# A change to a kernel

A Trainium2 kernel in raw Bass. Each change is traced through the code before it is run; then its result is given, and at the end why.

## The inputs

From the reference program:

~~~python
D_MODEL = 1024
BATCH = 1
SEQ = 512
DEPTH = 1
DEC_BATCH = 8
DEC_SEQ = 1
PAST_LEN = 4096
PAGE_SIZE = 128
A_WIDTH = D_MODEL
A_GROUPS = 8
A_GROUP_DIM = A_WIDTH // A_GROUPS
A_CHUNK = 128
B_DK = 128
B_DV = 128
B_HEADS = D_MODEL // B_DV
B_QK = B_HEADS * B_DK
B_V = B_HEADS * B_DV
C_QKV = 2 * B_QK + B_V
B_CONV = 4
B_CHUNK = 64
N_MEM = 256
M_HEADS = 4
M_HEAD_DIM = D_MODEL // M_HEADS
M_Q = M_HEADS * M_HEAD_DIM
N_GROUPS = 4
EXP_PER_GROUP = 8
N_EXPERTS = N_GROUPS * EXP_PER_GROUP
TOP_K = 2
D_EXPERT = 512
EPS = 1e-6
PROJ_SIZES = (A_WIDTH, A_WIDTH, C_QKV, B_V, B_HEADS, B_HEADS, M_Q, 3 * D_MODEL)
PROJ_WIDTH = 2 * A_WIDTH + C_QKV + B_V + 2 * B_HEADS + M_Q + 3 * D_MODEL
kernel_name = 'hybrid_gmlp_gdn_memxattn_hiermoe_step'
F32 = jnp.float32
~~~

The reference program's inputs, by name, type and shape:

~~~text
x_prompt: float32 [1, 512, 1024]
x_sample: float32 [8, 1, 1024]
mem_prompt: float32 [1, 256, 1024]
cache_mem_k: float32 [1, 8, 256, 4, 256]
cache_mem_v: float32 [1, 8, 256, 4, 256]
state_gdn: float32 [1, 8, 8, 128, 128]
state_conv: float32 [1, 8, 3, 3072]
norm_mix: float32 [1, 1024]
w_in: float32 [1, 1024, 10256]
b_gate: float32 [1, 3072]
w_s: float32 [1, 8, 128, 128]
b_s: float32 [1, 8, 128]
norm_a_v: float32 [1, 1024]
w_conv: float32 [1, 4, 3072]
a_log: float32 [1, 8]
dt_bias: float32 [1, 8]
norm_gdn_out: float32 [1, 128]
norm_mem: float32 [1, 1024]
w_mem_kv: float32 [1, 1024, 2048]
w_o: float32 [1, 1024, 1024]
norm_ffn: float32 [1, 1024]
w_router_group: float32 [1, 1024, 4]
b_router_group: float32 [1, 4]
w_router_expert: float32 [1, 1024, 32]
b_router_expert: float32 [1, 32]
w_exp_gate: float32 [1, 4, 8, 1024, 512]
w_exp_up: float32 [1, 4, 8, 1024, 512]
w_exp_down: float32 [1, 4, 8, 512, 1024]
norm_final: float32 [1024]
~~~

## The kernel

This version passes the check below. Parts that the changes do not touch are left out, as marked.

~~~python
from contextlib import ExitStack
import numpy as np
import concourse.bass as bass
from concourse import mybir
F32 = mybir.dt.float32
F32R = mybir.dt.float32r
BF16 = mybir.dt.bfloat16
I32 = mybir.dt.int32
ALU = mybir.AluOpType
ACT = mybir.ActivationFunctionType
AX = mybir.AxisListType
D = 1024
SEQ = 512
NS = 8
T = SEQ + NS
HALF = T // 2
KD = D // 128
NM = 256
NH = 8
MH = 4
CH = 128
NCH = SEQ // CH
BLK = 256
NG, EPG = 4, 8
NE = NG * EPG
DE = 512
CAP = 64
TT, NT = 104, 5
EPS = 1e-6
NPAIR = NE // 2
SC = 2 * KD
BLOCKS = [("av", 4), ("au", 4), ("mk", 4), ("mv", 4), ("ga", 4), ("qm", 4), ("gb", 4), ("z", 4),
          ("gc", 4), ("qkv", 12), ("wo", 4)]
BLOCK_KIND = [name for name, n in BLOCKS for _ in range(n)]
FIRST_BLOCK = {name: BLOCK_KIND.index(name) for name, _ in BLOCKS}
NBLK = len(BLOCK_KIND)
WO_BLOCK = FIRST_BLOCK["wo"]
WO_TILE = 2 * WO_BLOCK
QKV_TILE = 2 * FIRST_BLOCK["qkv"]
CONST = {}
# ... lines 41 to 47 stand in the diff
NCONST = _at
PARAM = {}
# ... lines 50 to 56 left out
def make_constants():
    c = np.zeros((128, NCONST), np.float32)
    p, f = np.arange(128)[:, None], np.arange(128)[None, :]
    def put(name, value):
        a, b = CONST[name]
        c[:, a:b] = value
# ... lines 63 to 69 left out
    put("merge", np.concatenate([below(s) for s in (2, 4, 8, 16, 32, 64)], axis=1))
    put("slots", np.arange(CAP))
    put("rounds", CAP * np.arange(1, 9))
# ... lines 73 to 78 stand in the diff
    return c
def make_schedule():
    after = {}
    def put(j, *events):
        after.setdefault(j, []).extend(events)
# ... lines 84 to 136 left out
def build_step(nc, a, o):
    ctx = ExitStack()
    with ctx:
        def sem(name):
            return ctx.enter_context(nc.semaphore(name))
# ... lines 142 to 151 left out
        def place(name, shape, region, off=0, dt=F32):
            return nc.alloc_sbuf_tensor_at(name, shape, dt, offset=base + 4 * (words[region] + off))
        def fixed(name, shape, dt=F32):
# ... lines 155 to 160 left out
        consts = fixed("consts", [128, NCONST])
        params = fixed("params", [128, NPARAM])
        rstd = fixed("rstd", [128, T])
# ... lines 164 to 180 left out
        n_rounds = fixed("n_rounds", [1, 8], I32)
        def const(name, rows=128):
            x, y = CONST[name]
            return consts[0:rows, x:y]
        def param(name, i=None, n=1):
            x, y = PARAM[name]
            return params[:, x:y] if i is None else params[:, x + i:x + i + n]
# ... lines 188 to 208 left out
        x1 = place("x1", [128, KD, T], "M")
# ... lines 210 to 212 left out
        h2 = place("h2", [128, KD, T], "ZG")
        ht_h = place("ht_h", [128, KD, T], "HT", 0, F32R)
# ... lines 215 to 225 stand in the diff
        xpad = [place(f"xpad{i}", [128, 528], "CQ", i * 528) for i in range(2)]
        cacc = [place(f"cacc{i}", [128, T], "CQ", 1056 + i * T) for i in range(2)]
        cvs = place("cvs", [128, 24, 4, NS], "CQ", 2112)
        cvs_sum = place("cvs_sum", [128, 24, NS], "CQ", 2880)
        s_rows = place("s_rows", [128, 2, 1024], "CQ", 0)
        s_kq = place("s_kq", [128, NS, 32], "MKV", 3336)
        s_sv = place("s_sv", [128, 2, NH, NS], "CQ", 2048)
# ... lines 233 to 238 stand in the diff
        ext = place("ext", [128, 24, 4, NS], "MKV", 1024)
        convp = place("convp", [128, 24, 3], "MKV", 1792)
# ... lines 241 to 250 left out
        k_tok = place("k_tok", [NS, NH, 128], "RAW")
        u_tok = place("u_tok", [NS, NH, 128], "RAW", 1024)
        u_diag = [place(f"u_diag{i}", [NS, NS, 128], "RAW", 2048 + 1024 * i) for i in range(2)]
# ... lines 254 to 260 stand in the diff
        moe_at = [0]
        def moe_buf(name, shape, dt=F32):
            t = place(name, shape, "MKV", 864 + moe_at[0], dt)
            moe_at[0] += (int(np.prod(shape[1:])) // (2 if dt == BF16 else 1) + 7) // 8 * 8
            assert moe_at[0] <= 4096 - 864
            return t
# ... lines 267 to 271 left out
        oh2 = moe_buf("oh2", [TT, NT, EPG])
        w8 = moe_buf("w8", [TT, NT, EPG])
        prod32 = moe_buf("prod32", [TT, NT, NG, EPG])
        comb = moe_buf("comb", [TT, NT, NE])
# ... lines 276 to 282 stand in the diff
        zoff = [0]
        def moe_z(name, shape, dt=F32):
            t = place(name, shape, "ZG", zoff[0], dt)
# ... lines 286 to 302 stand in the diff
                for h in range(2)]
        const_in = sem("const_in")
# ... lines 305 to 308 left out
        tile_mm = sem("tile_mm")
        psum_free = [sem(f"psum_free{i}") for i in range(3)]
        tile_act = sem("tile_act")
        sq_ready, rstd_ready = sem("sq_ready"), sem("rstd_ready")
# ... lines 313 to 321 left out
        out_mem, out_av, out_conv, out_st, out_y = (sem(n) for n in
# ... lines 323 to 337 left out
        delta_act = [sem(f"delta_act{i}") for i in range(2)]
        st_zero = sem("st_zero")
# ... lines 340 to 360 stand in the diff
        act_chain = sem("act_chain")
        block = ctx.enter_context(nc.Block())
# ... lines 363 to 373 left out
        def _(sp):
# ... lines 375 to 379 left out
            def load_kv(n):
                if n >= 4:
                    sp.wait_ge(kv_used, n - 3)
                src = a["cache_k"][n] if n < NS else a["cache_v"][n - NS]
                sp.dma_start(kv_ring[:, n % 4, :], src).then_inc(kv_loaded[n % 4], 16)
            def pair(w, e, n):
                return a[w][bass.ds(e, n)].rearrange("o p (k n) -> p o k n", o=n, n=DE if w != "w_down" else D)
            def load_pair(e, used=None):
                if used is not None:
                    sp.wait_ge(gate_mm, used)
# ... lines 390 to 410 left out
            for ev in SCHEDULE:
# ... lines 412 to 443 left out
                elif ev[0] == "conv_s":
# ... lines 445 to 448 left out
                    sp.wait_ge(tile_mm, WO_TILE)
# ... lines 450 to 474 left out
            sp.wait_ge(rounds_set, 1)
            rounds = sp.value_load(n_rounds[0:1, 0:1], min_val=1, max_val=9)
            with sp.If(rounds > 1):
# ... lines 478 to 487 stand in the diff
            sp.wait_ge(out_conv, 32)
            sp.wait_ge(out_s0, 16)
        @block.tensor
        def _(pe):
            mm = nc.tensor.matmul
# ... lines 493 to 496 left out
            def sum_rows(out, src, ready, base_count, n, start=0):
                for k in range(KD):
                    pe.wait_ge(ready, base_count + k + 1)
                    for hf in range(2):
                        w = n // 2
                        last = mm(out[:, hf, 0:w], const("ones"), src[:, k, hf * w:(hf + 1) * w],
                                  start=(k == 0), stop=(k == KD - 1))
                return last
            def tile(j):
# ... lines 506 to 529 left out
                cs = slice(i * 128, (i + 1) * 128)
# ... lines 531 to 551 left out
            def delta(c):
# ... lines 553 to 573 left out
                        last = nc.tensor.transpose(out[:, u, :], src(4 * hh + u, u), const("ident"))
# ... lines 575 to 660 left out
                                lambda h, u: dl[hh][10][:, u, :])
                each("wk", wk)
# ... lines 663 to 732 stand in the diff
                    cs = slice(hf * 512, (hf + 1) * 512)
                    for f in range(DE // 128):
                        last = two(pp[2][:, hf, :], act_t[:, f, :], e_down[0][:, f, cs], e_down[1][:, f, cs],
                                   f == 0, f == DE // 128 - 1)
                    last.then_inc(y_mm, 1)
            pe.wait_ge(const_in, 32)
            for ev in SCHEDULE:
# ... lines 740 to 742 left out
                elif e == "x_sumsq":
                    begin(ev)
                    sum_rows(side, x_sq, sq_ready, 0, T).then_inc(side_mm, 1)
                elif e == "m_sumsq":
                    begin(ev)
                    sum_rows(side, mem_sq, sq_ready, 8, NM).then_inc(side_mm, 1)
                elif e == "a_sumsq":
                    begin(ev)
                    sum_rows(side, a_sq, a_sq_ready, 0, T).then_inc(side_mm, 1)
# ... lines 752 to 903 left out
                elif e in ("sd_ktok", "sd_utok"):
# ... lines 905 to 907 left out
                    for h in range(NH):
                        src = s_u[:, h, :] if e == "sd_utok" else qkv[:, NH + h, SEQ:T]
# ... lines 910 to 946 left out
                elif e == "f_sum":
# ... lines 948 to 953 left out
                    if k == KD - 1:
                        last.then_inc(fin_mm, 1)
                elif e == "router":
                    pe.wait_ge(wr_split, 1)
                    pe.wait_ge(h_lo, 32)
                    narrow(pp[0][0:NG + NE], w_r_h, w_r_l, hr_h, hr_l).then_inc(router_mm, 1)
                    pe.wait_ge(lg_t_ready, 1)
                    for t in range(NT):
                        last = nc.tensor.transpose(pp[0][0:TT, 0, t * (NG + NE):(t + 1) * (NG + NE)],
                                                   lg_t[:, t * TT:(t + 1) * TT],
                                                   const("ident", NG + NE)[:, 0:NG + NE])
                    last.then_inc(logits_mm, 1)
# ... lines 966 to 972 stand in the diff
                            last = nc.tensor.transpose(
                                pp[1 + t % 3][0:TT, k // 4, (k % 4) * 128:(k % 4 + 1) * 128],
                                h2[:, k, t * TT:(t + 1) * TT], const("ident"))
                        last.then_inc(ht_mm, 1)
                elif e == "rank":
# ... lines 978 to 983 left out
                    for s in range(NT):
                        last = mm(pp[0][:, 1, 160:160 + NE], ones_b[:], hit[:, s, :],
# ... lines 986 to 1003 stand in the diff
            chain = [0]
            def link(ins):
                chain[0] += 1
                ins.then_inc(act_chain, 1)
                act.wait_ge(act_chain, chain[0])
            def split_hi(b):
                act.wait_ge(raw_loaded[b % 2], 16 * (b // 2 + 1))
                if b >= 2:
                    act.wait_ge(tile_mm, 2 * (b - 1))
                fn(w_h[b % 2][:], raw[b % 2][:], ACT.Copy).then_inc(hi_ready, 1)
            def squares(dst, src, done):
                for k in range(KD):
                    fn(dst[:, k, :], src[:, k, :], ACT.Square).then_inc(done, 1)
            def root_mean(ps, n, w):
                dst = rstd[:, 0:w].rearrange("p (a n) -> p a n", a=2)
                link(fn(dst, ps[:, :, 0:w // 2], ACT.Ln, bias=const("eps"), scale=1.0 / n))
                return fn(rstd[:, 0:w], rstd[:, 0:w], ACT.Exp, scale=-0.5)
            def tile(j):
# ... lines 1022 to 1028 left out
                if what in ("av", "au"):
                    act.wait_ge(tile_mm, j + 1)
                    dst = av if what == "av" else au
                    fn(whole(dst[:, t, :]), ps, ACT.Gelu_apprx_tanh).then_inc(psum_free[j % 3], 1)
                elif what in ("ga", "gc"):
                    act.wait_ge(tile_mm, j + 1)
# ... lines 1035 to 1059 left out
            for ev in SCHEDULE:
# ... lines 1061 to 1161 left out
                elif e == "delta":
# ... lines 1163 to 1171 left out
                    for hh in range(2):
                        wp(hh, "turn_k")
                        for step, w_, dst in (("kb", dec_kb, 5), ("kd", dec_kd, 6)):
                            for u in range(4):
                                last = fn(dl[hh][dst][:, u, :], bank[hh][0][:, u, :], ACT.Copy,
                                          scale=w_[:, c, 4 * hh + u:4 * hh + u + 1])
                            last.then_inc(delta_act[hh], 1)
                        wp(hh, "turn_v")
                        for u in range(4):
                            last = fn(dl[hh][7][:, u, :], bank[hh][1][:, u, :], ACT.Copy,
                                      scale=beta[:, c, 4 * hh + u:4 * hh + u + 1])
# ... lines 1183 to 1192 left out
                elif e == "o_sum":
# ... lines 1194 to 1203 left out
                    link(fn(orn[:].rearrange("p (a n) -> p a n", a=2), pp[0][0:16, :, 0:HALF], ACT.Ln,
                            bias=const("eps", 16), scale=1.0 / 128))
                    fn(orn[:], orn[:], ACT.Exp, scale=-0.5).then_inc(on_rows, 1)
# ... lines 1207 to 1210 left out
                elif e == "m_split":
                    for k in range(KD):
                        act.wait_ge(on_done, k + 1)
                        fn(ht_h[:, k, :], mrg[:, k, :], ACT.Copy).then_inc(h_hi, 1)
                    act.wait_ge(wr_loaded, 16)
                    fn(w_r_h[:], w_r[:], ACT.Copy).then_inc(wr_hi, 1)
                elif e == "f_sum":
                    k = ev[1]
                    act.wait_ge(x1_ready, k + 1)
                    fn(h2[:, k, :], x1[:, k, :], ACT.Square).then_inc(sq_ready, 1)
                elif e == "f_sumsq":
                    nc.scalar.preload_act_table_set("natural_log_exp_and_others")
                    act.wait_ge(fin_mm, 1)
                    root_mean(pp[3], D, T).then_inc(rstd_ready, 1)
                    for k in range(KD):
                        act.wait_ge(h_norm, 16 + k + 1)
                        fn(hr_h[:, k, :], h2[:, k, :], ACT.Copy).then_inc(h_hi, 1)
                elif e == "router":
                    act.wait_ge(router_mm, 1)
                    fn(lg_t[:].rearrange("p (a n) -> p a n", a=2), pp[0][0:NG + NE, :, 0:HALF], ACT.Copy)\
                        .then_inc(lg_t_ready, 1)
                    act.wait_ge(lg_ready, 1)
# ... lines 1233 to 1254 stand in the diff
                            for j in range(2):
# ... lines 1256 to 1280 stand in the diff
            pool.wait_ge(const_in, 32)
            for ev in SCHEDULE:
                e = ev[0]
                if e == "tile":
# ... lines 1285 to 1290 left out
                    elif what == "gc":
                        out_of_psum(pool, j)
                        tt(mrg[:, t, :], mrg[:, t, :], qc[:, t, :], ALU.add).then_inc(gc_added, 1)
# ... lines 1294 to 1309 left out
                elif e == "x_sumsq":
                    pool.wait_ge(ws_loaded, 32)
                    tt(ws_t[:], ws_t[:], const("triu").rearrange("p (o n) -> p o n", o=1)
                       .to_broadcast([128, NH, CH]), ALU.mult).then_inc(ws_masked, 1)
                elif e == "ba":
                    pool.wait_ge(wba_hi, 1)
                    tt(w_ba_l[:], w_ba[:], w_ba_h[:].bitcast(F32), ALU.subtract).then_inc(wba_split, 1)
                elif e == "sd_outer":
# ... lines 1318 to 1320 left out
                    tt(s0[:, h, :, :], s0[:, h, :, :], s_bc[:, 1, :, h:h + 1].to_broadcast([128, NS, 128]),
                       ALU.mult).then_inc(sd_dec, 1)
# ... lines 1323 to 1328 stand in the diff
            ts_ = nc.vector.tensor_scalar
            stt = nc.vector.scalar_tensor_tensor
            copy = nc.vector.tensor_copy
            chain = [0]
            def link(ins):
                chain[0] += 1
                ins.then_inc(dve_chain, 1)
                dve.wait_ge(dve_chain, chain[0])
            def weights_lo(b):
                dve.wait_ge(hi_ready, b + 1)
                tt(w_l[b % 2][:], raw[b % 2][:], w_h[b % 2][:].bitcast(F32), ALU.subtract).then_inc(lo_ready, 1)
            def normed(dst, src, gain, n, done):
                for k in range(KD):
                    stt(dst[:, k, :], src[:, k, :], param(gain, k), rstd[:, 0:n], ALU.mult, ALU.mult)\
                        .then_inc(done, 1)
# ... lines 1344 to 1352 left out
            def split_lo(lo, hi, src, at):
                for k in range(KD):
                    dve.wait_ge(h_hi, at + k + 1)
                    tt(lo[:, k, :], src[:, k, :], hi[:, k, :].bitcast(F32), ALU.subtract).then_inc(h_lo, 1)
# ... lines 1357 to 1399 left out
            for ev in SCHEDULE:
# ... lines 1401 to 1665 left out
                elif e == "router":
# ... lines 1667 to 1693 left out
                    tt(r8[:, :, 4:8, 1], gl, wide(g_top, 4), ALU.subtract).then_inc(lg_ready, 1)
# ... lines 1695 to 1705 left out
                    o4 = one4.rearrange("p t (g o) -> p t g o", o=1).to_broadcast([TT, NT, NG, EPG])
                    def over_groups(x):
                        return x[:].rearrange("p t (o x) -> p t o x", o=1).to_broadcast([TT, NT, NG, EPG])
# ... lines 1709 to 1727 stand in the diff
                             hit[:], ALU.add, ALU.mult))
                    link(ts_(rank[:, :, 0:NE], rank[:, :, 0:NE], -1.0, None, ALU.add))
                    link(ts_(rank[:, :, NE:NE + 2], rank[:, :, 0:2], -float(CAP), None, ALU.add))
                    link(nc.vector.tensor_reduce(cnt[:, 0:1], pp[0][:, 1, 160:160 + NE], AX.X, ALU.max))
# ... lines 1732 to 1796 stand in the diff
    from concourse.bass_utils import run_bass_kernel_spmd as _run
# ... lines 1798 to 1806 left out
    part = {n: w_in[:, edge[i]:edge[i + 1]] for i, n in
# ... lines 1808 to 1820 left out
        axis=1)
    def rows(w, n):
        return w.reshape(NE, n, 128, -1).transpose(0, 2, 1, 3).reshape(NE, 128, -1)
# ... lines 1824 to 1858 left out
~~~

## The check

Each version is built for the chip and then run in the instruction-level simulator with its race detector on. The run must end, and the outputs must be finite and agree with the reference within bounds. A version can fail by a data race, a semaphore race, a deadlock, NaN or inf, wrong values, a read of memory that it has not written, or a refusal by the build. The simulator fills memory that was never written with NaN and refuses most reads of bytes that still belong to an earlier tile.

## Change 1, to the kernel above

~~~diff
--- before.py
+++ after.py
@@ -41,7 +41,7 @@
 _at = 0
 for _n, _w in [("ident", 128), ("ones", 128), ("triu", 128), ("strict", 128), ("first_t", 128),
                ("merge", 6 * 128), ("slots", CAP), ("rounds", 8), ("desc4", 4), ("desc8", 8),
-               ("eps", 1),
+               ("eps", 1), ("tok_hi", NT), ("tok_lo", NT),
                ("pick", 31), ("q_scale", 1), ("q_scale_all", 1)]:
     CONST[_n] = (_at, _at + _w)
     _at += _w
@@ -73,6 +73,9 @@
     put("desc4", np.arange(4, 0, -1))
     put("desc8", np.arange(8, 0, -1))
     put("eps", EPS)
+    tok = np.arange(128)[:, None] + TT * np.arange(NT)[None, :] + 1
+    put("tok_hi", tok // 256 * 256)
+    put("tok_lo", tok % 256)
     put("pick", np.arange(31) == 15)
     put("q_scale", np.where(p < NH, -0.5 * np.log(128.0), 0.0))
     put("q_scale_all", -0.5 * np.log(128.0))
@@ -215,11 +218,9 @@
         ht_l = place("ht_l", [128, KD, T], "HT", 8 * T, F32R)
         dl = [[place(f"dl{h}_{n}", [128, 4, 128], "HT", (11 * h + n) * 512) for n in range(11)]
               for h in range(2)]
-        h2p = [place(f"h2p{i}", [TT, NT, D], "HT", i * NT * D // 2, BF16) for i in range(3)]
-        h2r = [place(f"h2r{i}", [TT, D], "HT", 3 * NT * D // 2 + i * D) for i in range(2)]
-        lg_t = place("lg_t", [NG + NE, T], "HT", 3 * NT * D // 2 + 2 * D)
-        y_hi = place("y_hi", [128, D], "HT", 3 * NT * D // 2 + 2 * D, F32R)
-        y_lo = place("y_lo", [128, D], "HT", 3 * NT * D // 2 + 3 * D, F32R)
+        h2_tok = place("h2_tok", [TT, NT, D], "HT")
+        xg = [place(f"xg{i}", [128, D], "HT", NT * D + i * D) for i in range(2)]
+        lg_t = place("lg_t", [NG + NE, T], "HT", NT * D + 2 * D)
         mem = place("mem", [128, KD, NM], "CQ")
         mem_sq = place("mem_sq", [128, KD, NM], "CQ", 2048)
         qc = place("qc", [128, KD, T], "CQ")
@@ -233,6 +234,7 @@
         l2sq = [place(f"l2sq{i}", [128, SEQ], "CQ", 3072 + i * SEQ) for i in range(2)]
         osq = [place(f"osq{i}", [128, T], "HT", (8 + i) * T) for i in range(4)]
         x_res = place("x_res", [128, KD, T], "CQ")
+        y_sb = [place(f"y_sb{i}", [128, D], "CQ", i * D) for i in range(2)]
         mk = place("mk", [128, KD, NM], "MKV")
         mv = place("mv", [128, 2, D], "MKV", 2048)
         st = place("st", [128, NH, 128], "MKV")
@@ -254,7 +256,8 @@
         s0 = place("s0", [128, NH, NS, 128], "SPL")
         hr_h = place("hr_h", [128, KD, T], "RAW", 0, F32R)
         hr_l = place("hr_l", [128, KD, T], "RAW", KD * T, F32R)
-        fsq = place("fsq", [128, KD, T], "RA")
+        fsq = [place(f"fsq{i}", [128, KD, TT], "RAW", KD * TT * i) for i in range(2)]
+        yt = place("yt", [TT, NT, 2, D], "RA")
         e_gate = place("e_gate", [128, 2, KD, DE], "RA")
         e_up = place("e_up", [128, 2, KD, DE], "RAW")
         e_down = [place("e_down0", [128, DE // 128, D], "RA", 8192), place("e_down1", [128, DE // 128, D], "RAW", 8192)]
@@ -276,7 +279,7 @@
         strict_b = moe_buf("strict_b", [TT, TT], BF16)
         ones_b = moe_buf("ones_b", [TT, 128], BF16)
         hit = moe_buf("hit", [TT, NT, NE], BF16)
-        comb3 = moe_buf("comb3", [TT, NT, NE, 3], BF16)
+        vals = moe_buf("vals", [TT, NT, NE + 2, 6], BF16)
         comb_r = moe_buf("comb_r", [TT, NT, NE])
         rank = moe_buf("rank", [TT, NT, NE + 2])
         cnt = moe_buf("cnt", [128, NE + 16])
@@ -286,17 +289,19 @@
             zoff[0] += (int(np.prod(shape[1:])) // (2 if dt == BF16 else 1) + 7) // 8 * 8
             assert zoff[0] <= 8 * T, name
             return t
-        sel = [moe_z(f"sel{i}", [TT, NT, 2, CAP], BF16) for i in range(2)]
+        sel = moe_z("sel", [TT, NT, 2, CAP], BF16)
         xt = moe_z("xt", [128, KD, 128])
         sg = moe_z("sg", [128, DE])
         act_r = moe_z("act_r", [128, DE])
         act_t = moe_z("act_t", [128, DE // 128, 128])
-        slot_w = moe_z("slot_w", [128, 8])
-        pair_w = moe_z("pair_w", [TT, NT, 2, 3], BF16)
-        ident_b = moe_z("ident_b", [128, 128], BF16)
-        sel_t = [moe_z("sel_t0", [128, T], F32R),
-                 place("sel_t1", [128, T], "HT", 3 * NT * D // 2 + 4 * D, F32R)]
-        fill = moe_z("fill", [1, 8])
+        slot_w = [moe_z(f"slot_w{i}", [128, 1]) for i in range(2)]
+        slot_v = moe_z("slot_v", [128, 6])
+        slot_n = moe_z("slot_n", [128, 4])
+        rows_of = [moe_z(f"rows_of{i}", [128, 2], I32) for i in range(2)]
+        pair_v = moe_z("pair_v", [TT, NT, 2, 6], BF16)
+        fill = moe_z("fill", [128, 8])
+        h2_rows = nc.dram_tensor("h2_rows", (T, D), F32).ap()
+        y_rows = nc.dram_tensor("y_rows", (2 * T, D), F32).ap()
         pp = [ctx.enter_context(nc.psum_tensor(f"pp{i}", [128, 2, 512], F32)) for i in range(4)]
         side = pp[3]
         bank = [[pp[2 * h + i // 2][:, i % 2, :].rearrange("p (u n) -> p u n", u=4) for i in range(4)]
@@ -340,21 +345,22 @@
         xres_loaded, wr_loaded, wr_hi, wr_split = (sem(n) for n in
                                                    ("xres_loaded", "wr_loaded", "wr_hi", "wr_split"))
         x1_ready = sem("x1_ready")
-        router_mm, ht_mm, ht_hi, ht_lo = sem("router_mm"), sem("ht_mm"), sem("ht_hi"), sem("ht_lo")
+        router_mm, ht_mm, ht_out, h2_stored = sem("router_mm"), sem("ht_mm"), sem("ht_out"), sem("h2_stored")
         lg_ready, lg_exp, hit_ready, rank_mm, rounds_set = (sem(n) for n in (
             "lg_ready", "lg_exp", "hit_ready", "rank_mm", "rounds_set"))
         eg_loaded, eu_loaded = sem("eg_loaded"), sem("eu_loaded")
         ed_loaded = [sem(f"ed_loaded{i}") for i in range(2)]
-        sc_free = sem("sc_free")
-        sel_ready, pair_w_ready, gather_mm, xt_ready = (sem(n) for n in ("sel_ready", "pair_w_ready",
-                                                                         "gather_mm", "xt_ready"))
-        slot_w_ready, y_hi_ready = sem("slot_w_ready"), sem("y_hi_ready")
+        sel_ready, rows_mm, rows_ready = sem("sel_ready"), sem("rows_mm"), sem("rows_ready")
+        xg_loaded = [sem(f"xg_loaded{i}") for i in range(2)]
+        xt_mm, xt_ready = sem("xt_mm"), sem("xt_ready")
         gate_mm, gu_mm, silu_done, act_ready = (sem(n) for n in ("gate_mm", "up_mm", "silu_done", "act_ready"))
-        at_mm, at_out, y_mm, y_out = (sem(n) for n in ("act_turned_mm", "act_turned_out", "y_mm", "y_out"))
-        selt_mm, selt_out, sc_mm = (sem(n) for n in ("sel_turned_mm", "sel_turned_out", "sc_mm"))
+        at_mm, at_out, y_mm = sem("act_turned_mm"), sem("act_turned_out"), sem("y_mm")
+        y_act, y_dve = sem("y_left_half"), sem("y_right_half")
+        y_stored, y_free, xg_clear = sem("y_stored"), sem("y_free"), sem("xg_clear")
+        yt_loaded = [sem(f"yt_loaded{i}") for i in range(NT)]
+        y_sum, yt_mm, x2_ready = sem("y_sum"), sem("y_turned_mm"), sem("x2_ready")
         lg_t_ready, logits_mm = sem("lg_t_ready"), sem("logits_mm")
         sd_rows, sd_rows_out = sem("sd_rows"), sem("sd_rows_out")
-        ht_part, ht_mid = sem("ht_part"), sem("ht_mid")
         fin_mm, fin_sq, fin_done, rank_moved = (sem(n) for n in (
             "fin_mm", "fin_sq", "fin_done", "rank_moved"))
         dve_chain = sem("dve_chain")
@@ -478,10 +484,16 @@
                 with sp.Fori(1, rounds) as r:
                     with sp.Fori(0, NPAIR) as p:
                         load_pair(p * 2, r * NPAIR + p)
-            for k in range(KD):
-                sp.wait_ge(fin_done, k + 1)
-                sp.dma_start(o["y"][:, k * T:(k + 1) * T], x1[:, k, :]).then_inc(out_y, 16)
-            sp.wait_ge(out_y, 16 * KD)
+            sp.wait_ge(y_mm, rounds * (2 * NPAIR))
+            sp.wait_ge(y_free, rounds * NPAIR + 2)
+            for t in range(NT):
+                sp.dma_start(yt[:, t, :, :], y_rows.rearrange("(c t p) n -> t p c n", c=2, t=NT)[t])\
+                    .then_inc(yt_loaded[t], 16)
+            for t in range(NT):
+                sp.wait_ge(fin_done, t + 1)
+                sp.dma_start(o["y"].rearrange("p (k n) -> p k n", k=KD)[:, :, t * TT:(t + 1) * TT],
+                             x1[:, :, t * TT:(t + 1) * TT]).then_inc(out_y, 16)
+            sp.wait_ge(out_y, 16 * NT)
             sp.wait_ge(out_mem, 32)
             sp.wait_ge(out_av, 16)
             sp.wait_ge(out_st, 16)
@@ -663,70 +675,47 @@
                 each("uu", uu)
                 each("oo", oo)
                 each("ss", ss)
-            def gather(n, j):
+            def slot_rows(n):
                 pe.wait_ge(sel_ready, n + 1)
+                for t in range(NT):
+                    last = mm(pp[3][:, 0, 0:12], sel[:, t, :, :].rearrange("p a n -> p (a n)"),
+                              pair_v[:, t, :, :].rearrange("p a n -> p (a n)"), start=(t == 0), stop=(t == NT - 1))
+                last.then_inc(rows_mm, 1)
+            def turn_tokens(i, count):
+                pe.wait_ge(xg_loaded[i], count)
                 for k in range(KD):
-                    i = 0
-                    for t in range(NT):
-                        for src in h2p:
-                            last = mm(pp[0][:, k // 4, (k % 4) * 128:(k % 4 + 1) * 128],
-                                      src[:, t, k * 128:(k + 1) * 128], sel[j][:, t, :, :],
-                                      start=(i == 0), stop=(i == 3 * NT - 1))
-                            i += 1
-                last.then_inc(gather_mm, 1)
-            def scatter(n, j, s0_, s1_):
-                for s in range(s0_, s1_):
-                    dc, hf = s // 2, s % 2
-                    pe.wait_ge(sc_free, n * SC + s + 1)
-                    for part in (y_hi, y_lo):
-                        last = mm(pp[3][:, s % 2, 0:HALF], part[:, dc * 128:(dc + 1) * 128],
-                                  sel_t[1 - j][:, hf * HALF:(hf + 1) * HALF],
-                                  start=(part is y_hi), stop=(part is y_lo))
-                    last.then_inc(sc_mm, 1)
+                    last = nc.tensor.transpose(pp[0][:, k // 4, (k % 4) * 128:(k % 4 + 1) * 128],
+                                               xg[i][:, k * 128:(k + 1) * 128], const("ident"))
+                last.then_inc(xt_mm, 1)
             def two(out, lhs, w0, w1, start, stop):
                 for i, w in enumerate((w0, w1)):
                     rows = slice(i * CAP, (i + 1) * CAP)
                     last = mm(out[rows], lhs[:, rows], w, start=start, stop=stop, skip_group_check=True)
                 return last
-            def experts(n, j):
+            def experts(q, j):
+                n = q * 2 + j
                 pe.wait_ge(xt_ready, n + 1)
                 pe.wait_ge(eg_loaded, (n + 1) * 16)
                 for k in range(KD):
                     last = two(pp[1][:, 0, :], xt[:, k, :], e_gate[:, 0, k, :], e_gate[:, 1, k, :],
                                k == 0, k == KD - 1)
-                    if k == KD - 1:
-                        last.then_inc(gate_mm, 1)
-                    if k == 2:
-                        pe.wait_ge(y_out, n + 1)
-                    if k >= 3:
-                        scatter(n, j, k - 3, k - 2)
+                last.then_inc(gate_mm, 1)
+                pe.wait_ge(rows_ready, n + 1)
+                slot_rows(n + 1)
                 pe.wait_ge(eu_loaded, (n + 1) * 16)
                 for k in range(KD):
                     last = two(pp[1][:, 1, :], xt[:, k, :], e_up[:, 0, k, :], e_up[:, 1, k, :],
                                k == 0, k == KD - 1)
-                    if k == KD - 1:
-                        last.then_inc(gu_mm, 1)
-                    scatter(n, j, KD - 3 + k, KD - 2 + k)
-                pe.wait_ge(pair_w_ready, n + 1)
-                pe.wait_ge(silu_done, n + 1)
-                for t in range(NT):
-                    one = sel[j][:, t, :, :].rearrange("p a n -> p (a n)")
-                    mm(pp[1][:, 0, 0:6], one, pair_w[:, t, :, :].rearrange("p a n -> p (a n)"),
-                       start=(t == 0), stop=(t == NT - 1))
-                for t in range(NT):
-                    one = sel[j][:, t, :, :].rearrange("p a n -> p (a n)")
-                    dst = pp[2][:, 0, t * TT:(t + 1) * TT] if t < 4 else pp[2][:, 1, 0:TT]
-                    last = mm(dst, one, ident_b[0:TT, 0:TT], start=True, stop=True)
-                last.then_inc(selt_mm, 1)
-                gather(n + 1, 1 - j)
+                last.then_inc(gu_mm, 1)
+                turn_tokens(1 - j, (q + 1 + j) * 16)
                 pe.wait_ge(act_ready, n + 1)
                 for f in range(DE // 128):
-                    last = nc.tensor.transpose(pp[1][:, 0, f * 128:(f + 1) * 128], act_r[:, f * 128:(f + 1) * 128],
+                    last = nc.tensor.transpose(pp[3][:, 1, f * 128:(f + 1) * 128], act_r[:, f * 128:(f + 1) * 128],
                                                const("ident"))
                 last.then_inc(at_mm, 1)
-                scatter(n, j, SC - 3, SC)
                 pe.wait_ge(at_out, n + 1)
-                pe.wait_ge(selt_out, n + 1)
+                pe.wait_ge(y_act, n + 1)
+                pe.wait_ge(y_dve, n + 1)
                 for i in range(2):
                     pe.wait_ge(ed_loaded[i], (n + 1) * 16)
                 for hf in range(2):
@@ -966,7 +955,7 @@
                 elif e == "h_turn":
                     for t in range(ev[1], ev[2]):
                         if t >= 3:
-                            pe.wait_ge(ht_lo, t - 2)
+                            pe.wait_ge(ht_out, t - 2)
                         for k in range(KD):
                             if t == 0:
                                 pe.wait_ge(h_norm, 16 + k + 1)
@@ -986,18 +975,29 @@
                                   start=(s == 0), stop=(s == NT - 1))
                     last.then_inc(rank_mm, 1)
                 elif e == "moe":
-                    pe.wait_ge(ht_lo, NT)
+                    pe.wait_ge(ht_out, NT)
                     pe.wait_ge(rounds_set, 1)
                     rounds = pe.value_load(n_rounds[0:1, 0:1], min_val=1, max_val=9)
-                    gather(0, 0)
+                    slot_rows(0)
+                    turn_tokens(0, 16)
                     with pe.Fori(0, rounds) as r:
                         with pe.Fori(0, NPAIR // 2) as p:
                             for j in range(2):
-                                experts((r * (NPAIR // 2) + p) * 2 + j, j)
-                    pe.wait_ge(y_out, rounds * NPAIR + 1)
-                    scatter(rounds * NPAIR, 0, 0, SC)
+                                experts(r * (NPAIR // 2) + p, j)
                 elif e == "final":
-                    sum_rows(pp[0], fsq, fin_sq, 0, T).then_inc(fin_mm, 1)
+                    for t in range(NT):
+                        pe.wait_ge(y_sum, t + 1)
+                        if t >= 2:
+                            pe.wait_ge(x2_ready, t - 1)
+                        for k in range(KD):
+                            last = nc.tensor.transpose(pp[t % 2][:, k // 4, (k % 4) * TT:(k % 4 + 1) * TT],
+                                                       yt[:, t, 0, k * 128:(k + 1) * 128], const("ident", TT)[:, 0:TT])
+                        last.then_inc(yt_mm, 1)
+                        pe.wait_ge(fin_sq, t + 1)
+                        for k in range(KD):
+                            last = mm(pp[2 + t % 2][:, 0, 0:TT], const("ones"), fsq[t % 2][:, k, :],
+                                      start=(k == 0), stop=(k == KD - 1))
+                        last.then_inc(fin_mm, 1)
         @block.scalar
         def _(act):
             fn = nc.scalar.activation
@@ -1233,22 +1233,17 @@
                     link(fn(r8[:, :, 4:8, 0], r8[:, :, 4:8, 1], ACT.Exp))
                     fn(r8[:, :, 0:1, 3], r8[:, :, 0:1, 2], ACT.Exp).then_inc(lg_exp, 1)
                 elif e == "h_turn":
-                    def middle(t):
-                        act.wait_ge(ht_part, t + 1)
-                        fn(h2p[1][:, t, :], h2r[t % 2][:], ACT.Copy).then_inc(ht_mid, 1)
                     for t in range(ev[1], ev[2]):
                         act.wait_ge(ht_mm, t + 1)
-                        fn(h2p[0][:, t, :].rearrange("p (a n) -> p a n", a=2), pp[1 + t % 3][0:TT], ACT.Copy)\
-                            .then_inc(ht_hi, 1)
-                        if t > ev[1]:
-                            middle(t - 1)
-                    middle(ev[2] - 1)
+                        fn(h2_tok[:, t, :].rearrange("p (a n) -> p a n", a=2), pp[1 + t % 3][0:TT], ACT.Copy)\
+                            .then_inc(ht_out, 1)
                 elif e == "moe":
                     act.wait_ge(rounds_set, 1)
                     rounds = act.value_load(n_rounds[0:1, 0:1], min_val=1, max_val=9)
                     def tokens(n):
-                        act.wait_ge(gather_mm, n + 1)
+                        act.wait_ge(xt_mm, n + 1)
                         fn(xt[:].rearrange("p (a k) n -> p a (k n)", a=2), pp[0][:], ACT.Copy).then_inc(xt_ready, 1)
+                    fn(fill[:, 0:1], const("eps"), ACT.Copy).then_inc(y_act, 1)
                     tokens(0)
                     with act.Fori(0, rounds) as r:
                         with act.Fori(0, NPAIR // 2) as p:
@@ -1256,25 +1251,26 @@
                                 n = (r * (NPAIR // 2) + p) * 2 + j
                                 act.wait_ge(gate_mm, n + 1)
                                 fn(sg[:], pp[1][:, 0, :], ACT.Silu).then_inc(silu_done, 1)
-                                act.wait_ge(selt_mm, n + 1)
-                                fn(sel_t[j][:, 0:4 * TT], pp[2][:, 0, 0:4 * TT], ACT.Copy)
-                                fn(sel_t[j][:, 4 * TT:T], pp[2][:, 1, 0:TT], ACT.Copy).then_inc(selt_out, 1)
                                 tokens(n + 1)
                                 act.wait_ge(at_mm, n + 1)
-                                fn(act_t[:].rearrange("p a n -> p (a n)"), pp[1][:, 0, :], ACT.Copy)\
+                                fn(act_t[:].rearrange("p a n -> p (a n)"), pp[3][:, 1, :], ACT.Copy)\
                                     .then_inc(at_out, 1)
-                                act.wait_ge(slot_w_ready, n + 1)
-                                for hf in range(2):
-                                    act.wait_ge(y_mm, n * 2 + hf + 1)
-                                    fn(y_hi[:, hf * 512:(hf + 1) * 512], pp[2][:, hf, :], ACT.Copy,
-                                       scale=slot_w[:, 0:1]).then_inc(y_hi_ready, 1)
+                                act.wait_ge(rows_ready, n + 1)
+                                act.wait_ge(y_free, n + 1)
+                                act.wait_ge(y_mm, n * 2 + 1)
+                                fn(y_sb[j][:, 0:512], pp[2][:, 0, :], ACT.Copy, scale=slot_w[j][:, 0:1])\
+                                    .then_inc(y_act, 1)
                 elif e == "final":
-                    for k in range(KD):
-                        act.wait_ge(sc_free, rounds * (NPAIR * SC) + 2 + 2 * (k + 1))
-                        fn(fsq[:, k, :], x1[:, k, :], ACT.Square).then_inc(fin_sq, 1)
                     nc.scalar.preload_act_table_set("natural_log_exp_and_others")
-                    act.wait_ge(fin_mm, 2)
-                    root_mean(pp[0], D, T).then_inc(rstd_ready, 1)
+                    for t in range(NT):
+                        act.wait_ge(x2_ready, t + 1)
+                        if t >= 2:
+                            act.wait_ge(fin_mm, t)
+                        fn(fsq[t % 2][:], x1[:, :, t * TT:(t + 1) * TT], ACT.Square).then_inc(fin_sq, 1)
+                        act.wait_ge(fin_mm, t + 2)
+                        rs = rstd[:, t * TT:(t + 1) * TT]
+                        link(fn(rs, pp[2 + t % 2][:, 0, 0:TT], ACT.Ln, bias=const("eps"), scale=1.0 / D))
+                        fn(rs, rs, ACT.Exp, scale=-0.5).then_inc(rstd_ready, 1)
         @block.gpsimd
         def _(pool):
             tt = nc.gpsimd.tensor_tensor
@@ -1323,6 +1319,39 @@
                 elif e == "m_split":
                     pool.wait_ge(wr_hi, 1)
                     tt(w_r_l[:], w_r[:], w_r_h[:].bitcast(F32), ALU.subtract).then_inc(wr_split, 1)
+                elif e == "moe":
+                    pool.wait_ge(tile_mm, 2 * NBLK)
+                    for i in range(2):
+                        nc.gpsimd.memset(xg[i][:], 0.0).then_inc(xg_clear, 1)
+                    for t in range(NT):
+                        pool.wait_ge(ht_out, t + 1)
+                        nc.gpsimd.dma_start(h2_rows[t * TT:(t + 1) * TT, :], h2_tok[:, t, :]).then_inc(h2_stored, 16)
+                    pool.wait_ge(rounds_set, 1)
+                    rounds = pool.value_load(n_rounds[0:1, 0:1], min_val=1, max_val=9)
+                    def fetch(i):
+                        nc.gpsimd.indirect_dma_start(
+                            xg[i][:], None, h2_rows, bass.IndirectOffsetOnAxis(rows_of[i][:, 0:1], 0),
+                            bounds_check=T - 1, oob_is_err=False).then_inc(xg_loaded[i], 16)
+                    pool.wait_ge(xg_clear, 2)
+                    pool.wait_ge(h2_stored, 16 * NT)
+                    pool.wait_ge(rows_ready, 1)
+                    fetch(0)
+                    nc.gpsimd.memset(fill[:, 1:2], 0.0).then_inc(y_free, 1)
+                    nc.gpsimd.memset(fill[:, 3:4], 0.0).then_inc(y_free, 1)
+                    pool.wait_ge(y_free, 2)
+                    with pool.Fori(0, rounds) as r:
+                        with pool.Fori(0, NPAIR // 2) as p:
+                            for j in range(2):
+                                n = (r * (NPAIR // 2) + p) * 2 + j
+                                pool.wait_ge(rows_ready, n + 2)
+                                fetch(1 - j)
+                                pool.wait_ge(y_act, n + 2)
+                                pool.wait_ge(y_dve, n + 2)
+                                nc.gpsimd.indirect_dma_start(
+                                    y_rows, bass.IndirectOffsetOnAxis(rows_of[j][:, 1:2], 0), y_sb[j][:], None,
+                                    bounds_check=2 * T - 1, oob_is_err=False).then_inc(y_stored, 16)
+                                pool.wait_ge(y_stored, (n + 1) * 16)
+                                tt(fill[:, 4:5], fill[:, 3:4], fill[:, 3:4], ALU.mult).then_inc(y_free, 1)
         @block.vector
         def _(dve):
             tt = nc.vector.tensor_tensor
@@ -1709,19 +1738,19 @@
                     link(tt(comb[:].rearrange("p t (g x) -> p t g x", g=NG), over_groups(w8), o4, ALU.mult))
                     tt(hit[:].rearrange("p t (g x) -> p t g x", g=NG), over_groups(ing), o4, ALU.mult)\
                         .then_inc(hit_ready, 1)
-                elif e == "h_turn":
-                    def low(t):
-                        dve.wait_ge(ht_mid, t + 1)
-                        tt(h2p[2][:, t, :], h2r[t % 2][:], h2p[1][:, t, :], ALU.subtract).then_inc(ht_lo, 1)
-                    for t in range(ev[1], ev[2]):
-                        dve.wait_ge(ht_hi, t + 1)
-                        if t >= 2:
-                            dve.wait_ge(ht_lo, t - 1)
-                        tt(h2r[t % 2][:].rearrange("p (a n) -> p a n", a=2), pp[1 + t % 3][0:TT],
-                           h2p[0][:, t, :].rearrange("p (a n) -> p a n", a=2), ALU.subtract).then_inc(ht_part, 1)
-                        if t > ev[1]:
-                            low(t - 1)
-                    low(ev[2] - 1)
+                    link(tt(prod32[:], over_groups(oh2), o4, ALU.mult))
+                    def val(i, n=NE):
+                        return vals[:, :, 0:n, i:i + 1].rearrange("p t e o -> p t (e o)")
+                    def per_token(name):
+                        return const(name, TT).rearrange("p (t o) -> p t o", o=1).to_broadcast([TT, NT, NE])
+                    link(copy(val(0), comb[:]))
+                    link(tt(comb_r[:], comb[:], val(0), ALU.subtract))
+                    link(copy(val(1), comb_r[:]))
+                    tt(val(2), comb_r[:], val(1), ALU.subtract)
+                    copy(val(3), per_token("tok_hi"))
+                    copy(val(4), per_token("tok_lo"))
+                    link(ts_(val(5), prod32[:].rearrange("p t g x -> p t (g x)"), float(T), None, ALU.mult))
+                    copy(vals[:, :, NE:NE + 2, :], vals[:, :, 0:2, :])
                 elif e == "rank":
                     dve.wait_ge(rank_mm, 1)
                     link(stt(rank[:, :, 0:NE], pp[0][0:TT, 1, 0:NT * NE].rearrange("p (t n) -> p t n", t=NT), 1.0,
@@ -1732,65 +1761,66 @@
                     link(ts_(cnt[:, 8:16], const("rounds"), cnt[:, 0:1], None, ALU.is_lt))
                     link(nc.vector.tensor_reduce(cnt[:, 1:2], cnt[:, 8:16], AX.X, ALU.add))
                     ts_(n_rounds[0:1, 0:1], cnt[0:1, 1:2], 1.0, None, ALU.add).then_inc(rounds_set, 1)
-                    nc.vector.memset(fill[:, 0:1], 0.0).then_inc(sc_free, 2)
                 elif e == "moe":
                     dve.wait_ge(rounds_set, 1)
                     dve.wait_ge(ht_mm, NT)
                     rounds = dve.value_load(n_rounds[0:1, 0:1], min_val=1, max_val=9)
                     slots = const("slots", TT).rearrange("p (o a n) -> p o a n", o=1, a=1)\
                         .to_broadcast([TT, NT, 2, CAP])
-                    def one_hot(n, j, ex):
+                    def one_hot(ex):
                         at_ = rank[:, :, bass.ds(ex, 2)].rearrange("p t (e o) -> p t e o", o=1)
-                        tt(sel[j][:], slots, at_.to_broadcast([TT, NT, 2, CAP]), ALU.is_equal).then_inc(sel_ready, 1)
-                    def add_back(n, s0_, s1_):
-                        for s in range(s0_, s1_):
-                            dc, hf = s // 2, s % 2
-                            dve.wait_ge(sc_mm, n * SC + s + 1)
-                            xs = x1[:, dc, hf * HALF:(hf + 1) * HALF]
-                            tt(xs, pp[3][:, s % 2, 0:HALF], xs, ALU.add).then_inc(sc_free, 1)
-                    one_hot(0, 0, 0)
-                    copy(ident_b[:], const("ident"))
-                    c3 = [comb3[:, :, :, i:i + 1].rearrange("p t e o -> p t (e o)") for i in range(3)]
-                    link(copy(c3[0], comb[:]))
-                    link(tt(comb_r[:], comb[:], c3[0], ALU.subtract))
-                    link(copy(c3[1], comb_r[:]))
-                    link(tt(c3[2], comb_r[:], c3[1], ALU.subtract))
-                    for dst in (y_hi[:], y_lo[:], sel_t[1][:]):
-                        last = ts_(dst, consts[:, 0:dst.shape[1]], 0.0, None, ALU.mult)
-                    last.then_inc(y_out, 1)
+                        copy(pair_v[:], vals[:, :, bass.ds(ex, 2), :])
+                        tt(sel[:], slots, at_.to_broadcast([TT, NT, 2, CAP]), ALU.is_equal).then_inc(sel_ready, 1)
+                    def rows(n, j):
+                        dve.wait_ge(rows_mm, n + 1)
+                        for i in range(2):
+                            half = slice(i * CAP, (i + 1) * CAP)
+                            last = copy(slot_v[half, :], pp[3][half, 0, 6 * i:6 * i + 6])
+                        link(last)
+                        nc.vector.tensor_reduce(slot_w[j][:], slot_v[:, 0:3], AX.X, ALU.add)
+                        nc.vector.tensor_reduce(slot_n[:, 0:1], slot_v[:, 3:5], AX.X, ALU.add)
+                        link(nc.vector.tensor_reduce(slot_n[:, 1:2], slot_v[:, 3:6], AX.X, ALU.add))
+                        link(ts_(slot_n[:, 2:4], slot_n[:, 0:2], 0.0, 4096.0, ALU.is_equal, ALU.mult))
+                        stt(rows_of[j][:], slot_n[:, 0:2], -1.0, slot_n[:, 2:4], ALU.add, ALU.add)\
+                            .then_inc(rows_ready, 1)
+                    nc.vector.memset(fill[:, 2:3], 0.0).then_inc(y_dve, 1)
+                    one_hot(0)
+                    rows(0, 0)
                     with dve.Fori(0, rounds) as r:
                         with dve.Fori(0, NPAIR // 2) as p:
                             for j in range(2):
                                 n = (r * (NPAIR // 2) + p) * 2 + j
-                                ex = p * 4 + j * 2
-                                dve.wait_ge(gather_mm, n + 1)
-                                one_hot(n + 1, 1 - j, ex + 2)
-                                copy(pair_w[:], comb3[:, :, bass.ds(ex, 2), :]).then_inc(pair_w_ready, 1)
-                                add_back(n, 0, SC - 3)
-                                dve.wait_ge(selt_mm, n + 1)
-                                for i in range(2):
-                                    rows = slice(i * CAP, (i + 1) * CAP)
-                                    last = nc.vector.tensor_reduce(slot_w[rows, 0:1], pp[1][rows, 0, 3 * i:3 * i + 3],
-                                                                   AX.X, ALU.add)
-                                last.then_inc(slot_w_ready, 1)
+                                one_hot(p * 4 + j * 2 + 2)
+                                dve.wait_ge(y_act, n + 1)
+                                dve.wait_ge(y_free, n + 2)
+                                rows(n + 1, 1 - j)
                                 dve.wait_ge(silu_done, n + 1)
                                 dve.wait_ge(gu_mm, n + 1)
                                 tt(act_r[:], pp[1][:, 1, :], sg[:], ALU.mult).then_inc(act_ready, 1)
-                                add_back(n, SC - 3, SC)
-                                dve.wait_ge(slot_w_ready, n + 1)
-                                for hf in range(2):
-                                    dve.wait_ge(y_hi_ready, n * 2 + hf + 1)
-                                    cs = slice(hf * 512, (hf + 1) * 512)
-                                    last = stt(y_lo[:, cs], pp[2][:, hf, :], slot_w[:, 0:1], y_hi[:, cs].bitcast(F32),
-                                               ALU.mult, ALU.subtract)
-                                last.then_inc(y_out, 1)
+                                dve.wait_ge(y_mm, n * 2 + 2)
+                                ts_(y_sb[j][:, 512:], pp[2][:, 1, :], slot_w[j][:, 0:1], None, ALU.mult)\
+                                    .then_inc(y_dve, 1)
                         dve.wait_ge(sel_ready, (r + 1) * NPAIR + 1)
                         ts_(rank[:], rank[:], -float(CAP), None, ALU.add).then_inc(rank_moved, 1)
                         dve.wait_ge(rank_moved, r + 1)
-                    add_back(rounds * NPAIR, 0, SC)
                 elif e == "final":
-                    dve.wait_ge(rstd_ready, 2)
-                    normed(x1, x1, "norm_final", T, fin_done)
+                    for t in range(NT):
+                        dve.wait_ge(yt_loaded[t], 16)
+                        tt(yt[:, t, 0, :], yt[:, t, 0, :], yt[:, t, 1, :], ALU.add).then_inc(y_sum, 1)
+                        def finish(t):
+                            dve.wait_ge(rstd_ready, 2 + t)
+                            for k in range(KD):
+                                xs = x1[:, k, t * TT:(t + 1) * TT]
+                                last = stt(xs, xs, param("norm_final", k), rstd[:, t * TT:(t + 1) * TT],
+                                           ALU.mult, ALU.mult)
+                            last.then_inc(fin_done, 1)
+                        if t:
+                            finish(t - 1)
+                        dve.wait_ge(yt_mm, t + 1)
+                        xs = x1[:, :, t * TT:(t + 1) * TT].rearrange("p (a k) n -> p a k n", a=2)
+                        tt(xs, pp[t % 2][:, :, 0:4 * TT].rearrange("p a (k n) -> p a k n", k=4), xs, ALU.add)\
+                            .then_inc(x2_ready, 1)
+                    finish(NT - 1)
 def kernel(**inputs):
     import numpy as _np
     import concourse.bacc as _bacc
~~~

### Trace

1. The hunks, in order.
- Constants `tok_hi` and `tok_lo` are added, NT columns each.
- HT region: `h2_tok` 0..5120 words, `xg` 5120..7168, `lg_t` moved to 7168.
- CQ gets `y_sb` at 0..2048. RAW gets two `fsq`, RA gets `yt`.
- MKV: `vals` replaces `comb3`.
- ZG: one `sel`, two `slot_w`, plus `slot_v`, `slot_n`, `rows_of`, `pair_v` and a wider `fill`. Two DRAM tensors are new.
- Semaphores are renamed or added.
- SP: final loads of `yt`, and output by token tile.
- PE: `slot_rows`, `turn_tokens`, `experts`, `final`.
- ACT: `h_turn`, `moe`, `final`. Pool: a new `moe`. DVE: `vals`, `rows`, `moe`, `final`.

2. Space. `moe_z` words: 320+1024+512+512+512+16+8+8+16+32+8 = 2968, below 8*T = 4160. `vals` is 5*34*6/2 = 510, padded to 512, against 240 before. The printed `moe_buf` sizes come to about 1500 of 3232; the rest are left out. `yt` is 5*2*1024 = 10240 words in RA, where `e_gate` and `e_down0` already span 12288. HT now ends at 7688, below the `dl` span of 11264.

3. Do index values survive bf16? `tok` runs 1..520 for real tokens. `tok_hi` is 0, 256 or 512; `tok_lo` is below 256; T = 520 is 65*8, so all are exact. One hit per slot gives sums tok and tok+520*oh2. Less 1 they are rows 0..519 and 0..1039. An empty slot gives 0-1+4096 = 4095, beyond both `bounds_check` values, so it is skipped. `(c t p)` puts token t*TT+p of choice c at c*520+t*104+p, the same numbering. That each token has one first and one second expert rests on the omitted `oh2` lines.

4. DVE chains in the router. `comb`, `val(0)`, `comb_r`, `val(1)` and `prod32` are each linked before their readers. `val(2)`, `val(3)` and `val(4)` are unlinked, but `link(... val(5) ...)` follows them before `copy(vals[:, :, NE:NE + 2, :], ...)`. That last copy is followed by the links of `rank` before `one_hot(0)` reads it. The Trainium skill warns of stale same-engine reads; these waits stand between each pair.

5. Aliases before moe. `h2` occupies ZG. DVE writes `sel` after `ht_mm` NT; ACT's write of `fill` follows its own `ht_mm` waits through `h_turn`; Pool waits for `ht_out` NT. `h2_tok` and `lg_t` overlie `ht_h`/`ht_l`, whose tile readers precede `router_mm` and `ht_mm` on PE; the skill page on TensorE says matmuls complete in program order. `xg` clearing waits for `tile_mm` 2*NBLK, the full tile count, so `ht_l` is spent. `pp[3]` is read by ACT for turn t=2, and PE waits `ht_out` NT before `slot_rows(0)`.

6. Prologue. DVE: `y_dve`=1, `one_hot(0)` gives `sel_ready`=1. PE `slot_rows(0)` gives `rows_mm`=1; `rows(0, 0)` gives `rows_ready`=1. Pool has `xg_clear`=2 and `h2_stored`=80, then fetches, giving `xg_loaded[0]`=16, then `y_free`=2. PE `turn_tokens(0, 16)` gives `xt_mm`=1; ACT has `y_act`=1 and then `xt_ready`=1.

7. Trip n=0. PE passes `xt_ready` 1, runs gate, waits `rows_ready` 1, and `slot_rows(1)` needs `sel_ready` 2 from DVE's first act in the trip. DVE waits `y_act` 1 and `y_free` 2, both there, then `rows(1, 1)` gives `rows_ready`=2. Pool fetches into `xg[1]`, count 16; PE waits (0+1+0)*16 = 16. ACT turns PSUM into `xt`, then awaits `at_mm` 1; DVE's `act_ready` needs only `silu_done` 1 and `gu_mm` 1. PE sees `y_act`, `y_dve` at 1 and runs down. Both reach 2, Pool scatters, `y_stored`=16, `y_free`=3. No cycle.

8. Trip n=1: the fetch into `xg[0]` makes 32, PE waits (0+1+1)*16 = 32. Middle trip n=17 (q=8, j=1): PE waits 160 on `xg_loaded[0]`; fetches for even numbers 0..18 are ten, 160. Last trip: `one_hot` uses ex=32, held in columns NE and NE+1 with CAP already taken off; `vals` has NE+2 columns. `sel_ready` is then (r+1)*16+1, as waited.

9. Can `rows_of[1-j]` be rewritten while the previous scatter reads its offsets? `rows(n + 1, 1 - j)` follows `y_free` n+2, meaning trips 0..n-1 have passed `y_stored`. The scatter of n-1 used this slot and is complete. `slot_w[1-j]` was last read by ACT and DVE at n-1; `y_act` n+1 covers ACT's read, and `y_free` n+2, behind Pool's wait for `y_dve`, covers DVE's. ACT writes `y_sb[j]` after `y_free` n+1, so scatter n-2 has landed; DVE has the stronger wait. The slot closes.

10. Can a fetch overwrite `xg[1-j]` under PE? `rows_ready` n+2 follows `slot_rows(n+1)`, which follows `xt_ready` n+1 and so the transposes of n-1. Skipped rows keep zeros or an earlier finite token, and their results are never scattered. `sel` and `pair_v` single: DVE rewrites them after `rows_mm` of the previous pair.

11. PSUM. `pp[1]` bank 0 is rewritten after `xt_ready` n+2, and ACT's Silu precedes that. `pp[1]` bank 1 follows `act_ready`. `pp[3]` bank 0 follows `rows_ready` n+1; bank 1 follows `at_out`. `pp[2]` follows both evacuation counts. `pp[0]` is rewritten after the prior `xt_ready`. Different banks carry concurrent work.

12. `rows` arithmetic. Two PSUM copies precede one link, and the skill page on the queues has VectorE as strict FIFO. The `slot_w` and first `slot_n` reductions lie before a later link; the mask is linked before `stt`. The offsets leave with `rows_ready`. Outputs of reductions are fp32, int32 only at the final `stt`.

13. Final. SP waits `y_mm` 32*rounds and `y_free` 16*rounds+2, the exact totals, before overwriting RA. Each `yt` tile has its own semaphore. The transpose target is 4*104 = 416 columns of a bank. For t>=2, `x2_ready` t-1 frees `pp[t % 2]`. `fin_mm` starts at 1 from `f_sum`: ACT waits t for `fsq` reuse (tile t-2 done) and t+2 for its own sum. `pp[2 + t % 2]` is rewritten after `fin_sq` t+1, behind ACT's linked Ln of t-2. `rstd_ready` 2+t matches its start of 1. Normalising in place follows ACT's Square through that same count; the output DMA follows `fin_done` t+1. `fsq` overwrites `e_up` only after `x2_ready`, behind PE.

14. New operands: Pool touches only SBUF and DRAM; each VectorE instruction has at most one PSUM tensor; each matmul stays in one bank. DMA completion is awaited in full increments. `h2_stored` is shared by five DMAs, but only the total 80 is awaited.

15. Weighing: the riskiest access is the rewriting of `rows_of` beneath an indirect DMA, closed by `dve.wait_ge(y_free, n + 2)`. Remaining doubt sits in the omitted `oh2` lines and MKV neighbours. The forecast is that the version passes.

Verdict before the run: it passes the check (chance of passing: 80 in 100).

### Result

The version failed with a data race.

~~~text
RaceCondition: Single-core race (core 0)
READ(slot_v_200) without proper synchronization with prior op WRITE(slot_v_200) which is DVE instruction #752, but this READ is only synchronized with DVE instructions through #751.
Prior Instruction I-10444 : DVE TensorCopy wait:S[rows_mm]>=R[DVE_tmp_10440] out=[dt.float32@slot_v_200_set:[[6, 64], [1, 6]]] in=[dt.float32@pp3_set:[[1024, 64], [1, 6]]] 
Current Instruction I-10447 : DVE TensorReduce wait:S[dve_chain]>=140 out=[dt.float32@slot_w1_199_set:[[1, 128], [1, 1]]] in=[dt.float32@slot_v_200_set:[[6, 128], [1, 3]]] op=AluOpType.add axis=AxisListType.X 
~~~

## Trying a fix

The TensorReduce into `slot_w1` reads `slot_v`, whose first copy is DVE #752; its wait `dve_chain` >= 140 does not prove that copy, and the READ is only synchronized through #751. The second copy does carry an increment, so step 12 looks right for one pass. But `link` counts in the Python list `chain`, and the change calls `rows(n + 1, 1 - j)` inside `dve.Fori`. The body is written once: 140 is a constant, while the copy's `rows_mm` wait uses a register. On the first trip of p the count is true; from the second, `dve_chain` already stands above 140 and the wait holds back nothing. The two later links in `rows`, guarding `slot_n`, go stale likewise. One repair is waits that grow with n. A separate semaphore, raised three times per `rows` call, gives 3n+1, 3n+2 and 3n+3; the printed ACT links stand outside its loops.

~~~diff
--- before.py
+++ after.py
@@ -352,4 +352,5 @@
         ed_loaded = [sem(f"ed_loaded{i}") for i in range(2)]
         sel_ready, rows_mm, rows_ready = sem("sel_ready"), sem("rows_mm"), sem("rows_ready")
+        rows_step = sem("rows_step")
         xg_loaded = [sem(f"xg_loaded{i}") for i in range(2)]
         xt_mm, xt_ready = sem("xt_mm"), sem("xt_ready")
@@ -1773,13 +1774,16 @@
                         tt(sel[:], slots, at_.to_broadcast([TT, NT, 2, CAP]), ALU.is_equal).then_inc(sel_ready, 1)
                     def rows(n, j):
+                        def step(ins, i):
+                            ins.then_inc(rows_step, 1)
+                            dve.wait_ge(rows_step, n * 3 + i)
                         dve.wait_ge(rows_mm, n + 1)
                         for i in range(2):
                             half = slice(i * CAP, (i + 1) * CAP)
                             last = copy(slot_v[half, :], pp[3][half, 0, 6 * i:6 * i + 6])
-                        link(last)
+                        step(last, 1)
                         nc.vector.tensor_reduce(slot_w[j][:], slot_v[:, 0:3], AX.X, ALU.add)
                         nc.vector.tensor_reduce(slot_n[:, 0:1], slot_v[:, 3:5], AX.X, ALU.add)
-                        link(nc.vector.tensor_reduce(slot_n[:, 1:2], slot_v[:, 3:6], AX.X, ALU.add))
-                        link(ts_(slot_n[:, 2:4], slot_n[:, 0:2], 0.0, 4096.0, ALU.is_equal, ALU.mult))
+                        step(nc.vector.tensor_reduce(slot_n[:, 1:2], slot_v[:, 3:6], AX.X, ALU.add), 2)
+                        step(ts_(slot_n[:, 2:4], slot_n[:, 0:2], 0.0, 4096.0, ALU.is_equal, ALU.mult), 3)
                         stt(rows_of[j][:], slot_n[:, 0:2], -1.0, slot_n[:, 2:4], ALU.add, ALU.add)\
                             .then_inc(rows_ready, 1)
~~~

Call n leaves the new semaphore at 3n+3, so each wait demands exactly the increment just before it, in the prologue and in every trip and round. All three waits follow their own increments on the same queue, so no deadlock arises. The cost is one more semaphore and more register expressions on DVE. The remaining risk is a later fault, in a further trip or in `final`, that this race hid; the printed waits there appear closed. Chance of passing: 82 in 100.

The patched version passed the check.

The run confirms the cause and the cure: with targets of `n * 3 + i` the race is gone, and no later fault shows in the simulator (the patched version was not run on a chip). The patch restores the order that the frozen waits were written to give, adds none beyond it, and gives up no part of the change. The three waits were tested together, so none is proven alone. The printed code shows no other place to mend.

## Why change 1 failed

The deciding rule, from the code and the message: where nothing resets the semaphore, a wait in a runtime loop for an increment made on every trip needs a target that moves with the trip. Before the change the links of `moe` stood ahead of `dve.Fori`, and inside it `slot_w` was guarded by `dve.wait_ge(slot_w_ready, n + 1)`, a target that moves.

On a chip, the VectorE page's held model (no vendor document) likely covers the reported pair: the second copy's output starts at partition 64, the reduce's at 0, so the reduce waits for all earlier instructions. The two later frozen links lack that. `ts_` reads `slot_n` just written, and `stt` reads `ts_`'s output; the page measured stale same-engine reads without a semaphore. Wrong offsets are likely there (not run).

The trace in hindsight. Step 12 went wrong. It took "Two PSUM copies precede one link" and "the mask is linked before `stt`" as ordering on every trip, and leaned on VectorE being strict FIFO, although the VectorE page measured stale same-engine reads between consecutive instructions with no semaphore. It never gave `dve_chain` a number, though steps 7 and 8 did so for other semaphores of the loop. Step 15 carried the error on: it placed the remaining doubt in left-out lines, while the fault stood in printed ones.

The printed code showed the fault: `chain[0]` is a Python list entry, while `n = (r * (NPAIR // 2) + p) * 2 + j` is a runtime value. The kernel before the change kept its links on `c3` before the `Fori`, and the loop's `dve.wait_ge(rank_moved, r + 1)`, which the change left alone, has a target that moves. The change put a helper containing `link` both before the loop and inside it.

Step 4's links and step 13's `link` in `for t in range(NT)` are unrolled, so those closings stand.

To carry over. For each wait inside `Fori`, those in called helpers included, evaluate the target on the second trip. A target from a Python counter is frozen; if the loop raises that semaphore and nothing resets it, the target is already met and does not order that trip's work. Where nothing resets the semaphore, a constant target is enough only for an event that happens once. Queue order on VectorE does not replace that wait.
